# Placing the retention mixer's closing output transposes relative to the start of the out-projection

A Trainium2 kernel in Tile, reviewed for correctness before it was run.

## The reference

~~~python
import jax, jax.numpy as jnp
from jax import lax
import numpy as np
D_MODEL = 1024
BATCH = 1
SEQ = 1024
DEPTH = 2
DEC_BATCH = 1
DEC_SEQ = 32
PAST_LEN = 256
CHUNK = 64
N_MIXERS = 2
N_RET_LAYERS = (DEPTH + 1) // 2
N_GLA_LAYERS = DEPTH // 2
RET_HEADS = 4
RET_DK = D_MODEL // RET_HEADS
RET_DV = 2 * D_MODEL // RET_HEADS
RET_QK = RET_HEADS * RET_DK
RET_V = RET_HEADS * RET_DV
ROPE_BASE = 10000.0
GLA_HEADS = 4
GLA_DK = D_MODEL // 2 // GLA_HEADS
GLA_DV = D_MODEL // GLA_HEADS
GLA_QK = GLA_HEADS * GLA_DK
GLA_V = GLA_HEADS * GLA_DV
GLA_GATE_RANK = 16
GLA_TAU = 16.0
D_FF = 2816
CONV_W = 3
EPS = 1e-6
kernel_name = "hybrid_retention_gla_convffn_step"
def rmsnorm(x, g):
    xf = x.astype(jnp.float32)
    y = xf * lax.rsqrt(jnp.mean(xf * xf, axis=-1, keepdims=True) + EPS)
    return (y * g.astype(jnp.float32)).astype(x.dtype)
def rotary(x, pos):
    half = x.shape[-1] // 2
    inv = ROPE_BASE ** (-jnp.arange(half, dtype=jnp.float32) / half)
    ang = pos.astype(jnp.float32)[:, None] * inv[None, :]
    cos = jnp.cos(ang)[None, :, None, :]
    sin = jnp.sin(ang)[None, :, None, :]
    x1, x2 = x[..., :half], x[..., half:]
    return jnp.concatenate([x1 * cos - x2 * sin, x1 * sin + x2 * cos], axis=-1)
def run_chunked(step, S0, seqs):
    T = seqs[0].shape[1]
    if T <= CHUNK:
        return step(S0, seqs)
    n = T // CHUNK
    def to_chunks(a):
        return jnp.moveaxis(a.reshape((a.shape[0], n, CHUNK) + a.shape[2:]), 1, 0)
    S, out = lax.scan(step, S0, tuple(to_chunks(a) for a in seqs))
    out = jnp.moveaxis(out, 0, 1)
    return S, out.reshape((out.shape[0], T) + out.shape[3:])
def retention_chunk(S, xs, log_gamma):
    q, k, v = xs
    L = q.shape[1]
    idx = jnp.arange(L, dtype=jnp.float32)
    diff = idx[:, None] - idx[None, :]
    lg = log_gamma[:, None, None]
    decay = jnp.where(diff[None] >= 0.0, jnp.exp(lg * jnp.maximum(diff, 0.0)[None]), 0.0)
    scores = jnp.einsum('bihd,bjhd->bhij', q, k) * decay[None]
    intra = jnp.einsum('bhij,bjhe->bihe', scores, v)
    q_dec = jnp.exp(log_gamma[:, None] * (idx[None, :] + 1.0))
    cross = jnp.einsum('bihd,hi,bhde->bihe', q, q_dec, S)
    k_dec = jnp.exp(log_gamma[:, None] * (L - 1.0 - idx[None, :]))
    S_new = jnp.exp(log_gamma * L)[None, :, None, None] * S + jnp.einsum('bjhd,hj,bjhe->bhde', k, k_dec, v)
    return S_new, intra + cross
def retention_mixer(h, S0, pos, w_in, gn_g, w_out):
    B, T, _ = h.shape
    proj = h @ w_in
    q, k, v, g = jnp.split(proj, [RET_QK, 2 * RET_QK, 2 * RET_QK + RET_V], axis=-1)
    q = rotary(q.astype(jnp.float32).reshape(B, T, RET_HEADS, RET_DK), pos)
    k = rotary(k.astype(jnp.float32).reshape(B, T, RET_HEADS, RET_DK), pos) * (RET_DK ** -0.5)
    v = v.astype(jnp.float32).reshape(B, T, RET_HEADS, RET_DV)
    log_gamma = jnp.log1p(-jnp.exp2(-5.0 - jnp.arange(RET_HEADS, dtype=jnp.float32)))
    step = lambda S, xs: retention_chunk(S, xs, log_gamma)
    S, o = run_chunked(step, S0.astype(jnp.float32), (q, k, v))
    mu = jnp.mean(o, axis=-1, keepdims=True)
    var = jnp.mean(jnp.square(o - mu), axis=-1, keepdims=True)
    o = (o - mu) * lax.rsqrt(var + EPS) * gn_g.astype(jnp.float32)[None, None]
    o = o.reshape(B, T, RET_V).astype(h.dtype)
    return (jax.nn.silu(g) * o) @ w_out, S
def gla_chunk(S, xs):
    q, k, v, lg = xs
    L = q.shape[1]
    b = jnp.cumsum(lg, axis=1)
    causal = jnp.tril(jnp.ones((L, L), dtype=bool))
    expo = b[:, :, None] - b[:, None, :]
    expo = jnp.where(causal[None, :, :, None, None], expo, -jnp.inf)
    A = jnp.einsum('bihd,bjhd,bijhd->bhij', q, k, jnp.exp(expo))
    intra = jnp.einsum('bhij,bjhe->bihe', A, v)
    cross = jnp.einsum('bihd,bhde->bihe', q * jnp.exp(b), S)
    bL = b[:, -1]
    S_new = jnp.exp(bL)[..., None] * S + jnp.einsum('bjhd,bjhe->bhde', k * jnp.exp(bL[:, None] - b), v)
    return S_new, intra + cross
def gla_mixer(h, S0, w_in, w_a2, b_a, norm_g, w_out):
    B, T, _ = h.shape
    proj = h @ w_in
    q, k, v, r, a = jnp.split(proj, [GLA_QK, 2 * GLA_QK, 2 * GLA_QK + GLA_V, 2 * GLA_QK + 2 * GLA_V], axis=-1)
    q = q.astype(jnp.float32).reshape(B, T, GLA_HEADS, GLA_DK)
    k = k.astype(jnp.float32).reshape(B, T, GLA_HEADS, GLA_DK) * (GLA_DK ** -0.5)
    v = v.astype(jnp.float32).reshape(B, T, GLA_HEADS, GLA_DV)
    lg = jax.nn.log_sigmoid((a @ w_a2 + b_a).astype(jnp.float32)) / GLA_TAU
    lg = lg.reshape(B, T, GLA_HEADS, GLA_DK)
    S, o = run_chunked(gla_chunk, S0.astype(jnp.float32), (q, k, v, lg))
    o = o * lax.rsqrt(jnp.mean(o * o, axis=-1, keepdims=True) + EPS) * norm_g.astype(jnp.float32)[None, None]
    o = o.reshape(B, T, GLA_V).astype(h.dtype)
    return (jax.nn.silu(r) * o) @ w_out, S
def conv_ffn(h, conv_state, w_up, conv_w, conv_b, w_down):
    u = h @ w_up
    T = u.shape[1]
    ext = jnp.concatenate([conv_state.astype(u.dtype), u], axis=1)
    c = conv_b + ext[:, 0:T] * conv_w[0]
    for j in range(1, CONV_W):
        c = c + ext[:, j:j + T] * conv_w[j]
    gate, val = jnp.split(c, 2, axis=-1)
    return (jax.nn.silu(gate) * val) @ w_down, ext[:, T:]
def trunk(x, pos, ret_states, gla_states, conv_states,
          norm_mix, norm_ffn, norm_final,
          ret_w_in, ret_gn_g, ret_w_out,
          gla_w_in, gla_w_a2, gla_b_a, gla_norm_g, gla_w_out,
          ffn_w_up, ffn_conv_w, ffn_conv_b, ffn_w_down):
    new_ret, new_gla, new_conv = [], [], []
    for i in range(DEPTH):
        h = rmsnorm(x, norm_mix[i])
        j = i // N_MIXERS
        if i % N_MIXERS == 0:
            y, S = retention_mixer(h, ret_states[j], pos, ret_w_in[j], ret_gn_g[j], ret_w_out[j])
            new_ret.append(S)
        else:
            y, S = gla_mixer(h, gla_states[j], gla_w_in[j], gla_w_a2[j], gla_b_a[j], gla_norm_g[j], gla_w_out[j])
            new_gla.append(S)
        x = x + y
        h = rmsnorm(x, norm_ffn[i])
        y, cs = conv_ffn(h, conv_states[i], ffn_w_up[i], ffn_conv_w[i], ffn_conv_b[i], ffn_w_down[i])
        new_conv.append(cs)
        x = x + y
    return rmsnorm(x, norm_final), jnp.stack(new_ret), jnp.stack(new_gla), jnp.stack(new_conv)
def setup_inputs(seed: int = 0) -> dict:
    key = jax.random.key(seed)
    ks = jax.random.split(key, 24)
    nrm = lambda k, shape, s: jax.random.normal(k, shape, dtype=jnp.float32) * s
    D = D_MODEL
    return {
        "x_prompt": nrm(ks[0], (BATCH, SEQ, D), 1.0),
        "x_sample": nrm(ks[1], (DEC_BATCH, DEC_SEQ, D), 1.0),
        "state_ret": nrm(ks[2], (N_RET_LAYERS, DEC_BATCH, RET_HEADS, RET_DK, RET_DV), 0.5),
        "state_gla": nrm(ks[3], (N_GLA_LAYERS, DEC_BATCH, GLA_HEADS, GLA_DK, GLA_DV), 0.5),
        "cache_conv": nrm(ks[4], (DEPTH, DEC_BATCH, CONV_W - 1, 2 * D_FF), 1.0),
        "norm_mix": 1.0 + nrm(ks[5], (DEPTH, D), 0.02),
        "norm_ffn": 1.0 + nrm(ks[6], (DEPTH, D), 0.02),
        "norm_final": 1.0 + nrm(ks[7], (D,), 0.02),
        "ret_w_in": nrm(ks[8], (N_RET_LAYERS, D, 2 * RET_QK + 2 * RET_V), D ** -0.5),
        "ret_gn_g": 1.0 + nrm(ks[9], (N_RET_LAYERS, RET_HEADS, RET_DV), 0.02),
        "ret_w_out": nrm(ks[10], (N_RET_LAYERS, RET_V, D), RET_V ** -0.5),
        "gla_w_in": nrm(ks[11], (N_GLA_LAYERS, D, 2 * GLA_QK + 2 * GLA_V + GLA_GATE_RANK), D ** -0.5),
        "gla_w_a2": nrm(ks[12], (N_GLA_LAYERS, GLA_GATE_RANK, GLA_QK), GLA_GATE_RANK ** -0.5),
        "gla_b_a": nrm(ks[13], (N_GLA_LAYERS, GLA_QK), 0.01),
        "gla_norm_g": 1.0 + nrm(ks[14], (N_GLA_LAYERS, GLA_HEADS, GLA_DV), 0.02),
        "gla_w_out": nrm(ks[15], (N_GLA_LAYERS, GLA_V, D), GLA_V ** -0.5),
        "ffn_w_up": nrm(ks[16], (DEPTH, D, 2 * D_FF), D ** -0.5),
        "ffn_conv_w": nrm(ks[17], (DEPTH, CONV_W, 2 * D_FF), CONV_W ** -0.5),
        "ffn_conv_b": nrm(ks[18], (DEPTH, 2 * D_FF), 0.01),
        "ffn_w_down": nrm(ks[19], (DEPTH, D_FF, D), D_FF ** -0.5),
    }
def reference(x_prompt, x_sample, state_ret, state_gla, cache_conv,
              norm_mix, norm_ffn, norm_final,
              ret_w_in, ret_gn_g, ret_w_out,
              gla_w_in, gla_w_a2, gla_b_a, gla_norm_g, gla_w_out,
              ffn_w_up, ffn_conv_w, ffn_conv_b, ffn_w_down):
    weights = (norm_mix, norm_ffn, norm_final,
               ret_w_in, ret_gn_g, ret_w_out,
               gla_w_in, gla_w_a2, gla_b_a, gla_norm_g, gla_w_out,
               ffn_w_up, ffn_conv_w, ffn_conv_b, ffn_w_down)
    B = x_prompt.shape[0]
    ret0 = jnp.zeros((N_RET_LAYERS, B, RET_HEADS, RET_DK, RET_DV), jnp.float32)
    gla0 = jnp.zeros((N_GLA_LAYERS, B, GLA_HEADS, GLA_DK, GLA_DV), jnp.float32)
    conv0 = jnp.zeros((DEPTH, B, CONV_W - 1, 2 * D_FF), x_prompt.dtype)
    pos_p = jnp.arange(x_prompt.shape[1], dtype=jnp.int32)
    y_prompt, ret_p, gla_p, conv_p = trunk(x_prompt, pos_p, ret0, gla0, conv0, *weights)
    pos_s = PAST_LEN + jnp.arange(x_sample.shape[1], dtype=jnp.int32)
    y_sample, ret_s, gla_s, conv_s = trunk(x_sample, pos_s, state_ret, state_gla, cache_conv, *weights)
    return (y_prompt, y_sample, ret_p, ret_s, gla_p, gla_s, conv_p, conv_s)
_drawn_inputs = setup_inputs
def setup_inputs(seed=0):
    import zlib
    import numpy as np
    out = dict(_drawn_inputs(seed))
    spreads = {}
    factors = {'norm_final': 2.859,
     'ret_gn_g': 3.52,
     'gla_b_a': 8.0,
     'gla_norm_g': 6.459,
     'ffn_conv_b': 5.482}
    for name, (base, spread) in spreads.items():
        noise = np.random.default_rng([zlib.crc32(name.encode()), seed]).standard_normal(out[name].shape)
        drawn = base * np.exp(spread * noise) if base else spread * noise
        out[name] = __import__('jax').numpy.asarray(drawn.astype(out[name].dtype))
    for name, factor in factors.items():
        out[name] = (out[name] * factor).astype(out[name].dtype)
    return out
~~~

## The kernel before

This version passed the check below.

Parts that the change does not touch are left out, as marked.

~~~python
from contextlib import ExitStack
import numpy as np
import concourse.bass as bass
import concourse.tile as tile
from concourse import mybir
from concourse._compat import with_exitstack
F32 = mybir.dt.float32
F32R = mybir.dt.float32r
U32 = mybir.dt.uint32
AF = mybir.ActivationFunctionType
ALU = mybir.AluOpType
PSUM = bass.MemoryType.PSUM
P = 128
D = 1024
KT = 8
TP = 1024
TS = 32
T = TP + TS
PAST = 256
CH = [(0, 352), (352, 352), (704, 352)]
TH = 264
CQ = [(c * TH, TH) for c in range(4)]
CM = [(0, 384), (384, 384), (768, 288)]
RH, RDK, RDV = 4, 256, 512
GH, GDK, GDV = 4, 128, 256
NF = 22
NUP = 44
EPS = 1e-6
TAU = 16.0
LEVELS = (64, 32, 16, 8, 4, 2, 1)
LOW = (8, 4, 2, 1)
GAMMA = [1.0 - 2.0 ** (-5 - h) for h in range(RH)]
def minors(c):
    c0, n = CM[c]
    out = []
    o = 0
    while o < n:
        ln = min(128, n - o)
        out.append((o, c0 + o, ln))
# ... lines 40 to 42 left out
def trunk_kernel(ctx: ExitStack, tc: tile.TileContext, io):
    nc = tc.nc
    V, S, G, PE = nc.vector, nc.scalar, nc.gpsimd, nc.tensor
    def pool(name, bufs=1, **kw):
        return tc.tile_pool(name=name, bufs=bufs, reuse_waits="tile", **kw)
# ... lines 48 to 51 left out
    def const(name, shape, dt=F32, pl=None):
        t = (pl or cp).tile(shape, dt, tag=name, name=name)
        nc.sync.dma_start(t, io[name])
        return t
    def order(ins, after):
        tc.add_manual_dep(ins.ins, after.ins.name,
# ... lines 58 to 60 left out
    XA = bp.tile([P, 2 * KT * T], F32R, tag="XA", name="XA")
    xh, xl = [XA[:, j * KT * T:(j + 1) * KT * T].rearrange("p (k t) -> p k t", k=KT) for j in range(2)]
    R = bp.tile([P, T], F32, tag="R", name="R")
    rc = bp.tile([P, 12], F32, tag="rc", name="rc")
    gcol = const("gcol", [P, 5, KT])
    ones = cp.tile([P, P], F32, tag="ones", name="ones")
# ... lines 67 to 71 left out
    def raw_tile(name):
        return wp.tile([P, D], F32, tag="raw", name=name, bufs=3)
    def w_tile(name):
        return wp.tile([P, D], F32R, tag="w", name=name, bufs=10)
    def load_w(src, dst=None, after=None):
# ... lines 77 to 81 left out
        if after is not None:
            for a, b in zip(ins, after):
                if b is not None:
                    order(a, b)
        return hi, lo
    ahead = {}
# ... lines 88 to 90 left out
    def weights(*key):
        return ahead.pop(key) if key in ahead else load_w(io[key[0]][key[1:]])
    def proj(ps, w, c0, n):
        hi, lo = w
# ... lines 95 to 102 left out
    def sumsq(ss, kt, src, n, on_dve=False):
# ... lines 104 to 113 left out
        else:
            sq = nps[0].tile([P, 384], F32, tag="sq", name=f"sq{uid()}", bufs=sqb[0])
# ... lines 116 to 125 left out
    def rsqrt(r_, t_, m_):
# ... lines 127 to 129 left out
        else:
            order(S.activation(t_, m_, AF.Ln), table[0])
            last_r[0] = S.activation(r_, t_, AF.Exp, scale=-0.5)
            order(last_r[0], table[0])
        V.tensor_tensor(t_, r_, r_, op=ALU.mult)
        V.scalar_tensor_tensor(t_, t_, -0.5, m_, op0=ALU.mult, op1=ALU.mult)
        V.scalar_tensor_tensor(r_, t_, 1.5, r_, op0=ALU.add, op1=ALU.mult)
    def rms_a(ss, c, ps, again=False, after=None):
# ... lines 138 to 142 left out
        for m in range(3):
            for s_ in ss:
                mm = PE.matmul(ps[:, m:m + 1], s_[:, m * P:m * P + P], ones[:, 0:1],
                               start=s_ is ss[0], stop=s_ is ss[-1])
                if after is not None:
                    order(mm, after)
        tm = nps[0].tile([P, 2, 3], F32, tag="tm", name=f"tm{i}", bufs=2)
        m_, t_ = tm[:, 0], tm[:, 1]
# ... lines 151 to 153 left out
        dg = nps[0].tile([P, 3, P], F32, tag="dg", name=f"dg{i}", bufs=1)
        V.tensor_tensor(dg, ident.unsqueeze(1).to_broadcast([P, 3, P]),
                        r_.unsqueeze(2).to_broadcast([P, 3, P]), op=ALU.mult)
        return dg
# ... lines 158 to 167 left out
    def ln_exp_table(after):
        table[0] = S.preload_act_table_set("natural_log_exp_and_others")
        if after is not None:
            order(table[0], after)
    def rms_row(ss, c0, n, ps, after=None, join=False):
        i = uid()
# ... lines 174 to 177 left out
        for j, s_ in enumerate(ss):
            mm = PE.matmul(ps, ones, s_[:, :n], start=j == 0, stop=j == len(ss) - 1)
            if after is not None:
                order(mm, after)
        m_ = nps[0].tile([P, 384], F32, tag="dg", name=f"rm{i}", bufs=1)[:, :n]
        t_ = nps[0].tile([P, 384], F32, tag="sq", name=f"rt{i}", bufs=2)[:, :n]
# ... lines 184 to 186 left out
    def new_ss(depth=1):
        return [nps[0].tile([P, 384], F32, tag="ss", name=f"ss{uid()}", bufs=2 * depth) for _ in range(2)]
    def sample_x(pl):
        xs = pl.tile([P, KT, P], F32R, tag="xs", name=f"xs{uid()}")
# ... lines 191 to 221 left out
    ORD = (1, 2, 6, 5, 7, 4, 3)
    FIRST = {(0, 1): (1, 2, 5, 6, 7, 4, 3), (1, 0): (1, 2, 6, 4, 5, 7, 3)}
# ... lines 224 to 243 left out
    def seven(X, wsrc, sm, snap_room, begin, put, first):
# ... lines 245 to 273 left out
        def product(f, s, i, after):
# ... lines 275 to 285 left out
            for kt in range(4):
# ... lines 287 to 289 left out
                if after is not None and kt == 0:
                    order(mm, after)
                PE.matmul(ps, wh[:, k], x[:, 1, kt], start=False, stop=False, skip_group_check=True)
                mm = PE.matmul(ps, wl[:, k], x[:, 0, kt], start=False, stop=kt == 3, skip_group_check=True)
# ... lines 294 to 315 left out
    ident = cp.tile([P, P], F32, tag="ident", name="ident")
    def ones_ident():
        nc.sync.dma_start(ident, io["ident"])
    gk = []
    def gla_constants(gp):
        ba = gp.tile([P, GH], F32, tag="ba", name="ba")
        smask = gp.tile([P, 384], F32, tag="smask", name="smask")
        dmask = gp.tile([P, P], F32, tag="dmask", name="dmask")
        lmask = gp.tile([P, 4, P // 2], U32, tag="lmask", name="lmask")
        wa = gp.tile([P, KT, 32], F32R, tag="wa", name="wa")
        w2s = gp.tile([96, GH * GDK], F32R, tag="w2s", name="w2s")
        gk.extend([ba, smask, dmask, lmask, wa, w2s])
        nc.sync.dma_start(ba, io["ba"])
        nc.sync.dma_start(smask, io["smask"])
# ... lines 330 to 340 left out
    def retention():
        es = ExitStack()
        qkp = es.enter_context(pool("qkp"))
        XP = XA.rearrange("p (c f j k t) -> p c f j k t", c=4, f=2, j=2, k=4)
# ... lines 345 to 347 left out
        def qk_tile():
            return qkp.tile([P, 2, 2, TH], F32, tag="qk", name=f"qk{uid()}", bufs=4)
        cs = es.enter_context(pool("cs", side="right")).tile([P, 2 * T], F32, tag="cs", name="cs")
# ... lines 351 to 356 left out
        root = S.preload_act_table_set("sqrt_and_others")
        order(root, last_silu[0])
        pp = es.enter_context(pool("rps", space=PSUM))
        ra = es.enter_context(pool("ra", side="right"))
        rb = es.enter_context(pool("rb", side="right"))
        rp = es.enter_context(pool("rp", side="right"))
        def rsm(name):
            return pp.tile([P, 512], F32, tag="sm", name=name, bufs=2)
        def split_state(st):
            i = uid()
            sh = rp.tile([P, 2, RDV], F32R, tag="Sh", name=f"Sh{i}", bufs=2)
            sl = rp.tile([P, 2, RDV], F32R, tag="Sl", name=f"Sl{i}", bufs=2)
# ... lines 369 to 371 left out
        xs = rp.tile([P, KT, P], F32R, tag="xs", name="xsr")
        def value_weights(h):
            dst = [None] * 3 + [[rb.tile([P, D], F32R, tag="wx", name=f"wx{uid()}", bufs=2) for _ in range(2)]]
# ... lines 375 to 378 left out
        for h in range(RH):
            wv, qk = wvs.pop(h), qks.pop(h)
            qks[h + 1] = []
            st, norms = None, (norms if h else [])
            qs = rp.tile([P, 2, 2, TS], F32, tag="qs", name=f"qs{uid()}", bufs=2)
            def before(m):
                i = uid()
                t0 = m * P
                L = P if m < 8 else TS
# ... lines 388 to 395 left out
                if samp:
                    s_in = rp.tile([P, 2, RDV], F32, tag="Si", name=f"S{i}")
                    nc.sync.dma_start(s_in, io["state_ret"][h].rearrange("(d p) e -> p d e", p=P))
                sg = ra.tile([P, 4, P], F32, tag="sg", name=f"sg{i}", bufs=3)[:, :, :L]
                nc.sync.dma_start(sg, io["scr_sg"][4 * h:4 * h + 4, :, t0:t0 + L].rearrange("e p t -> p e t"))
                pss = pp.tile([P, 512], F32, tag="sm", name=f"pss{i}", bufs=2)
# ... lines 402 to 404 left out
                pm = ra.tile([P, P], F32, tag="pm", name=f"pm{i}", bufs=2)
                V.tensor_tensor(pm[:L, :L], pss[:L, :L], rmask[:L, h, :L], op=ALU.mult)
                ph = ra.tile([P, P], F32R, tag="ph", name=f"ph{i}", bufs=2)
                if samp:
                    stack_left(ph[:, :L], pm[:L, :L], 1.0)
                else:
                    pl = ra.tile([P, P], F32R, tag="pl", name=f"pl{i}", bufs=2)
                    S.copy(ph, pm)
                    V.tensor_tensor(pl, pm, ph.bitcast(F32), op=ALU.subtract)
                pk = pp.tile([P, 2, P], F32, tag="sm", name=f"pk{i}", bufs=2)
                for d in range(2):
                    PE.transpose(pk[:L, d], kv[:, d, off:off + L], ident)
                kh = ra.tile([P, 2, P], F32R, tag="kh", name=f"kh{i}", bufs=2)
                kd = rcol[:L, h, li:li + 1]
                if samp:
                    stack_left(kh, pk[:L], kd)
                else:
                    kl = ra.tile([P, 2, P], F32R, tag="kl", name=f"kl{i}", bufs=2)
# ... lines 423 to 429 left out
                psv = pp.tile([P, RDV], F32, tag="v", name=f"psv{i}")
# ... lines 431 to 433 left out
                value_rows(psv, wpart, t0, xs, x_at)
                while norms and not samp:
                    norms.pop(0)(rsm)
                vh = ra.tile([P, RDV], F32R, tag="vh", name=f"vh{i}", bufs=2)
                if samp:
                    stack_v(vh, psv, None)
                else:
                    vl = ra.tile([P, RDV], F32R, tag="vl", name=f"vl{i}", bufs=2)
# ... lines 442 to 455 left out
            def after(ctx):
                nonlocal st, last_root
                m, i, t0, L, samp, li, s_in, sg, qv, off, ph, pl, kh, kl, vh, vl = ctx
                if m == 8:
                    st = s_in
                cross = st is not None
                if cross:
                    sh, sl = split_state(st)
                    qh = ra.tile([P, 2, P], F32R, tag="qh", name=f"qh{i}", bufs=2)
                    ql = ra.tile([P, 2, P], F32R, tag="ql", name=f"ql{i}", bufs=1)
                    S.copy(qh[:, :, :L], qv[:, :, off:off + L])
                    V.tensor_tensor(ql[:, :, :L], qv[:, :, off:off + L], qh[:, :, :L].bitcast(F32),
                                    op=ALU.subtract)
                po = pp.tile([P, RDV], F32, tag="out", name=f"po{i}")
                if cross:
                    for d in range(2):
                        PE.matmul(po[:L], qh[:, d, :L], sh[:, d], start=d == 0, stop=False)
                        PE.matmul(po[:L], ql[:, d, :L], sh[:, d], start=False, stop=False)
                        PE.matmul(po[:L], qh[:, d, :L], sl[:, d], start=False, stop=False)
                pu = pp.tile([P, 2, RDV], F32, tag="pj", name=f"pu{i}", bufs=2)
                if samp:
                    PE.matmul(po[:L], ph[:, :L], vh, start=False, stop=True)
                    for d in range(2):
                        PE.matmul(pu[:, d], kh[:, d], vh, start=True, stop=True)
                else:
                    PE.matmul(po, ph, vh, start=not cross, stop=False)
                    PE.matmul(po, pl, vh, start=False, stop=False)
                    PE.matmul(po, ph, vl, start=False, stop=True)
                    for d in range(2):
                        PE.matmul(pu[:, d], kh[:, d], vh, start=True, stop=False)
                        PE.matmul(pu[:, d], kl[:, d], vh, start=False, stop=False)
                        PE.matmul(pu[:, d], kh[:, d], vl, start=False, stop=True)
                sn = rp.tile([P, 2, RDV], F32, tag="S", name=f"Sn{i}", bufs=2)
                if cross:
                    V.scalar_tensor_tensor(sn, st, float(GAMMA[h] ** L), pu, op0=ALU.mult, op1=ALU.add)
                else:
                    S.copy(sn, pu)
                st = sn
                if m >= 7:
                    dst = io["o_ret_p"] if m == 7 else io["o_ret_s"]
                    nc.sync.dma_start(dst[h].rearrange("(d p) e -> p d e", p=P), sn)
                bs = rp.tile([P, 6], F32, tag="bs", name=f"bs{i}", bufs=2)
                mv = rp.tile([P, 2], F32, tag="mv", name=f"mv{i}", bufs=2)
                ab = rp.tile([P, 4], F32, tag="ab", name=f"ab{i}", bufs=2)
                V.bn_stats(bs[:L], po[:L])
                V.bn_aggr(mv[:L], bs[:L])
                V.tensor_scalar(ab[:L, 0:1], mv[:L, 1:2], rcol[:L, h, 3:4], EPS,
                                op0=ALU.mult, op1=ALU.add)
                last_root = S.activation(ab[:L, 1:2], ab[:L, 0:1], AF.Sqrt)
                order(last_root, root)
                V.reciprocal(ab[:L, 1:2], ab[:L, 1:2])
                V.tensor_tensor(ab[:L, 2:3], ab[:L, 1:2], rcol[:L, h, 2:3], op=ALU.mult)
                V.scalar_tensor_tensor(ab[:L, 3:4], mv[:L, 0:1], -1.0, ab[:L, 2:3],
                                       op0=ALU.mult, op1=ALU.mult)
                on = rp.tile([P, RDV], F32, tag="on", name=f"on{i}", bufs=2)
                S.activation(on[:L, :RDV], po[:L], AF.Identity, scale=ab[:L, 2:3], bias=ab[:L, 3:4])
                def norm(sm, i=i, on=on, L=L, t0=t0, h=h, sg=sg):
                    pt = sm(f"pt{i}").rearrange("p (e t) -> p e t", e=4)
                    for e in range(4):
                        PE.transpose(pt[:, e, :L], on[:L, e * P:e * P + P], ident[:L, :L])
                    ot = rp.tile([P, 4, P], F32, tag="ot", name=f"ot{i}", bufs=2)
                    V.tensor_tensor(ot[:, :, :L], pt[:, :, :L], sg, op=ALU.mult)
                    nc.sync.dma_start(scr_o[0][4 * h:4 * h + 4, :, t0:t0 + L].rearrange("e p t -> p e t"),
                                      ot[:, :, :L])
                norms.append(norm)
            for m in range(7):
                after(before(m))
            ctx = before(7), before(8)
            for c_ in ctx:
                after(c_)
        for f in norms:
            f(rsm)
        ln_exp_table(last_root)
        es.close()
    def ret_in(XP, qk_tile, cs, decays):
        es = ExitStack()
        cos, sin = cs[:, :T], cs[:, T:]
        pp = es.enter_context(pool("rin", space=PSUM))
        gp = es.enter_context(pool("rgp", side="right"))
        XC = es.enter_context(pool("xc", side="right")).tile([P, 24 * TH], F32R, tag="XC", name="XC")
        AR = es.enter_context(pool("ari", side="right")).tile([P, 24 * TH], F32, tag="ARi", name="ARi")
        ln_exp_table(None)
        def sm(name):
            return pp.tile([P, 512], F32, tag="ps", name=f"{name}{uid()}", bufs=8)
        first = ExitStack()
        spare = first.enter_context(pool("sp", side="right")).tile([P, 24 * TH], F32, tag="sp", name="sp")
        xr = [a[:, o * TH:(o + 8) * TH].rearrange("p (k t) -> p k t", k=KT)
              for a, o in ((spare, 0), (AR, 0), (AR, 8), (AR, 16))]
        X = [{1: XP[:, 2 * s, 0], 2: XP[:, 2 * s, 1], 5: XP[:, 2 * s + 1, 0], 3: XP[:, 2 * s + 1, 1]}
             for s in range(2)]
        def more(s, tile_):
            X[s].update(zip((6, 7, 4), [tile_[:, o * 8 * TH:(o + 1) * 8 * TH].rearrange(
                "p (j k t) -> p j k t", j=2, k=4) for o in range(3)]))
        more(0, XC)
        room = rooms(u=(AR, [0, 8 * TH, 12 * TH], 4 * TH), sn=(AR, [o * TH for o in (4, 5, 6, 7, 16, 17)], TH),
                     ts=ring(18 * TH, 4 * TH, 1, AR))
        def fetch(c, per):
            for kt in range(0, KT, per):
                nc.sync.dma_start(xr[c][:, kt:kt + per], io["xP"][:, c, kt:kt + per])
        w0 = {}
        fetch(0, 2)
        def pair(kt, c):
            for k in (kt, kt + 1):
                a = xr[c][:, k]
                V.scalar_tensor_tensor(a, a, gcol[:, 0, k:k + 1], R[:, c * TH:c * TH + TH],
                                       op0=ALU.mult, op1=ALU.mult)
            h, l_ = [XP[:, c, kt // 4, j, kt % 4:kt % 4 + 2] for j in range(2)]
            S.copy(h, xr[c][:, kt:kt + 2])
            V.tensor_tensor(l_, xr[c][:, kt:kt + 2], h.bitcast(F32), op=ALU.subtract)
        def squares(c):
            per = 2 if c == 0 else 4
            sq = spare[:, (8 + c % 2 * 8) * TH:(16 + c % 2 * 8) * TH].rearrange("p (k t) -> p k t", k=KT)
            for kt in range(0, KT, per):
                ins = S.activation(sq[:, kt:kt + per], xr[c][:, kt:kt + per], AF.Square)
                if c == 0 and kt:
                    V.tensor_tensor(sq[:, 0:2], sq[:, 0:2], sq[:, kt:kt + 2], op=ALU.add)
            return sq, KT if c else 2, ins
        def row(c, sq, n, after):
            ps = sm("pn")[:, :TH]
            for i in range(n):
                mm = PE.matmul(ps, ones, sq[:, i], start=i == 0, stop=i == n - 1)
                if after is not None:
                    order(mm, after)
            V.tensor_scalar(sq[:, 0], ps, 1.0 / D, EPS, op0=ALU.mult, op1=ALU.add)
            rsqrt(R[:, c * TH:c * TH + TH], sq[:, 1], sq[:, 0])
        def parts(c):
            for kt in range(0, KT, 2):
                pair(kt, c)
# ... lines 584 to 614 left out
        U = {}
# ... lines 616 to 622 left out
        def store(f, s):
            u = U.pop((f, s))
            j, h = units[f]
            if j != "g":
# ... lines 627 to 630 left out
                return
            order(silu(u), last_r[0])
            for d in range(2):
                S.activation(u[:, d], u[:, d], AF.Copy, scale=gn[:, 2 * h + d:2 * h + d + 1])
# ... lines 635 to 675 left out
        more(1, es.enter_context(pool("xd", side="right")).tile([P, 24 * TH], F32R, tag="XD", name="XD"))
# ... lines 677 to 681 left out
        for _, s, k in sorted(seq):
# ... lines 683 to 688 left out
            if s == 1 and i in (2, 5) and f and turns:
                c, j = turns.pop(0)
                ts = room("ts")[:, :2 * TH].rearrange("p (j t) -> p j t", j=2)
                rotate(qk0[c][:, j], ts, c, TH)
# ... lines 693 to 698 left out
    def gla(closers):
# ... lines 700 to 703 left out
        def t384(pl, tag, dt=F32, bufs=2, w=384):
            return pl.tile([P, w], dt, tag=tag, name=f"{tag}_{uid()}", bufs=bufs)
# ... lines 706 to 743 left out
        def weigh(h, c, bqk):
            b, q, k = bqk
            c0, n = CM[c]
            X = {}
# ... lines 748 to 770 left out
            eL = g2.tile([P, 3], F32, tag="eL", name=f"eL{uid()}", bufs=2)
# ... lines 772 to 779 left out
        def scores(h, c, w):
# ... lines 781 to 783 left out
            pa = pp.tile([P, 3, P], F32, tag="lv", name=f"pa{uid()}", bufs=2)
# ... lines 785 to 792 left out
            A = t384(g1, "A", bufs=1)
# ... lines 794 to 797 left out
            for li, s in enumerate(LOW):
                pl = pp.tile([P, 3, P], F32, tag="lv", name=f"pl{uid()}", bufs=2)
# ... lines 800 to 803 left out
                for m0, m1, L in groups:
                    M, B = m1 - m0, L // (2 * s)
# ... lines 806 to 810 left out
            pkt = pp.tile([P, 3, P], F32, tag="lv", name=f"pkt{uid()}", bufs=2)
            for mi, (o, t0, L) in enumerate(mins):
                PE.transpose(pkt[:L, mi], kd[:, o:o + L], ident)
            Ahv, Alv, khv, klv = [t384(g2, t, F32R, 2).rearrange("p (m i) -> p m i", i=P)
                                  for t in ("Ah", "Al", "kh", "kl")]
# ... lines 816 to 829 left out
        def mix(h, c, u):
# ... lines 831 to 842 left out
            else:
                oraw = g2.tile([P, 3, GDV], F32, tag="oraw", name=f"oraw{uid()}", bufs=2)
            ss = g2.tile([P, 3, 4], F32, tag="gss", name=f"gss{uid()}", bufs=2)
            vs = {}
            def split_state(st, tag):
                sh = g2.tile([P, GDV], F32R, tag=f"gSh{tag}", name=f"gSh{uid()}", bufs=1 if tag else 2)
                sl = g2.tile([P, GDV], F32R, tag=f"gSl{tag}", name=f"gSl{uid()}", bufs=1)
# ... lines 850 to 852 left out
            if c == 2:
                st = g2.tile([P, GDV], F32, tag="gSi", name=f"gS{uid()}")
                nc.sync.dma_start(st, io["state_gla"][h])
                s_in = st, *split_state(st, "i")
            def value(mi):
                o, t0, L = mins[mi]
                m = t0 // P
                pv = pp.tile([P, GDV], F32, tag="v", name=f"pv{uid()}", bufs=2)
# ... lines 861 to 864 left out
                vh = g2.tile([P, GDV], F32R, tag="vh", name=f"vh{uid()}", bufs=3)
# ... lines 866 to 869 left out
                vl = g2.tile([P, GDV], F32R, tag="vl", name=f"vl{uid()}", bufs=3)
# ... lines 871 to 874 left out
            def attend(mi):
# ... lines 876 to 882 left out
                pu = pp.tile([P, GDV], F32, tag="ou", name=f"ouu{uid()}", bufs=2)
# ... lines 884 to 889 left out
                sn = g2.tile([P, GDV], F32, tag="gS", name=f"gS{uid()}", bufs=2)
# ... lines 891 to 898 left out
                po = pp.tile([P, GDV], F32, tag="ou", name=f"ou{uid()}", bufs=2)
# ... lines 900 to 930 left out
            def store(lv, room):
                for e in range(2):
                    pt = lv("pt")[:, :3 * P].rearrange("p (m i) -> p m i", m=3)
                    for mi, (o, t0, L) in enumerate(mins):
                        PE.transpose(pt[:, mi, :L], oraw[:L, mi, e * P:e * P + P], ident[:L, :L])
                    ot = room()
                    S.copy(ot[:, :n], pt.rearrange("p m i -> p (m i)")[:, :n])
                    nc.sync.dma_start(scr_o[1][2 * h + e, :, c0:c0 + n], ot[:, :n])
            return finish, store
        asb = g1.tile([96, T], F32R, tag="asb", name="asb")
        p00 = qk_products(0, 0)
        def lv(name):
            return pp.tile([P, 3, P], F32, tag="lv", name=f"{name}{uid()}", bufs=2).rearrange("p m t -> p (m t)")
        run_tails(lv)
        def expln(*a, **kw):
            order(S.activation(*a, **kw), table[0])
        for f in closers:
            f()
        g2 = es.enter_context(pool("g2", side="right"))
        q00 = qk_out(0, p00)
        def gates_in(c):
            c0, n = CM[c]
            ps = pp.tile([P, 512], F32, tag="pj", name=f"pa{c0}", bufs=2)
            for kt in range(KT):
                PE.matmul(ps[:32, :n], wa[:, kt], xh[:, kt, c0:c0 + n], start=kt == 0, stop=False)
                PE.matmul(ps[:32, :n], wa[:, kt], xl[:, kt, c0:c0 + n], start=False, stop=kt == KT - 1)
            ar = g1.tile([32, GH * GDK], F32, tag="asr", name=f"asr{c0}")
            V.tensor_tensor(ar[:, :n], ps[:32, :n], R[:32, c0:c0 + n], op=ALU.mult)
            S.copy(asb[0:32, c0:c0 + n], ar[:, :n])
            S.copy(asb[64:96, c0:c0 + n], ar[:, :n])
            V.tensor_tensor(asb[32:64, c0:c0 + n], ar[:, :n], asb[0:32, c0:c0 + n].bitcast(F32),
                            op=ALU.subtract)
        units = [(h, c) for h in range(GH) for c in range(3)]
        gates_in(0)
        b00 = gate(*units[0])
        gates_in(1)
        gates_in(2)
        w = weigh(*units[0], (b00, *q00))
        xs = sample_x(g2)
        store = None
        for i, u in enumerate(units):
            nxt = units[i + 1] if i + 1 < len(units) else None
            if nxt:
                p = project(*nxt)
            if store:
                store[0]()
            sc = scores(*u, w)
            if store:
                store[1](lv, lambda: t384(g2, "ot"))
            store = mix(*u, sc)
            if nxt:
                w = weigh(*nxt, p)
        store[0]()
        tails.append(lambda sm: store[1](sm, lambda: w_tile(f"ot{uid()}").bitcast(F32)))
        es.close()
    scr_h = io["scr_h"]
    tails = []
    def run_tails(sm):
        while tails:
            tails.pop()(sm)
    def later(todo, k):
        for _ in range(min(k, len(todo))):
            todo.pop(0)()
    class Down:
        def __init__(self, nk, wsrc, hsrc, chunks, res, sm, keep, hold):
            self.nk, self.wsrc, self.hsrc, self.chunks, self.res, self.sm = nk, wsrc, hsrc, chunks, res, sm
            self.hw = max(n for _, n in chunks)
            self.keep, self.hold, self.kept, self.ops = keep, hold, {}, {}
        def early(self, kt):
            c0, n = self.chunks[0]
            hr = raw_tile(f"he{uid()}")[:, :n]
            nc.sync.dma_start(hr, self.hsrc(kt)[:, c0:c0 + n])
            h = w_tile(f"hs{uid()}")
            S.copy(h[:, :n], hr)
            V.tensor_tensor(h[:, 512:512 + n], hr, h[:, :n].bitcast(F32), op=ALU.subtract)
            self.ops[0, kt] = load_w(self.wsrc(kt)), (h, h[:, 512:])
        def load(self, c, kt):
            if (c, kt) in self.ops:
                return
            c0, n = self.chunks[c]
            if kt not in self.keep:
                w = load_w(self.wsrc(kt))
            else:
                if kt not in self.kept:
                    self.kept[kt] = load_w(self.wsrc(kt), self.room("kw"))
                w = self.kept[kt]
            hr = self.room("hr")[:, :n]
            nc.sync.dma_start(hr, self.hsrc(kt)[:, c0:c0 + n])
            hh, hl = self.room("hh"), self.room("hl")
            S.copy(hh[:, :n], hr)
            V.tensor_tensor(hl[:, :n], hr, hh[:, :n].bitcast(F32), op=ALU.subtract)
            self.ops[c, kt] = w, (hh, hl)
        def run(self, room, evict, norm_a, norm_b, done, nxt=()):
            self.room = room
            nk, sm, keep = self.nk, self.sm, self.keep
            todo, ss, last = [], None, None
            for c, (c0, n) in enumerate(self.chunks):
                xr = room("xr")[:, :KT * n].rearrange("p (k t) -> p k t", k=KT)
                if c:
                    nc.sync.dma_start(xr, self.res[:, :, c0:c0 + n])
                prev, ss = ss, new_ss()
                kts = list(range(nk))
                if c:
                    kts = list(keep) + [k for k in kts if k not in keep]
                J = self.hold
                ps, dg = {}, [None]
                def mm(i, nt):
                    if nt not in ps:
                        ps[nt] = sm("pd")
                    k = slice(nt * P, nt * P + P)
                    w, h = self.ops[c, kts[i]]
                    o = ps[nt][:, :n]
                    PE.matmul(o, w[0][:, k], h[0][:, :n], start=i == 0, stop=False)
                    PE.matmul(o, w[0][:, k], h[1][:, :n], start=False, stop=False)
                    self.last_mm = PE.matmul(o, w[1][:, k], h[0][:, :n], start=False, stop=i == nk - 1)
                for i, kt in enumerate(kts):
                    self.load(c, kt)
                    if c == 0 and i == 3:
                        run_tails(sm)
                        nc.sync.dma_start(xr, self.res[:, :, c0:c0 + n])
                    if c == len(self.chunks) - 1 and i == nk - 3:
                        preload(*nxt)
                    if c == 0 and i < 2:
                        if i == 0:
                            ps.update({nt: sm("pd") for nt in range(KT)})
                            continue
                        for nts in ((2, 4, 5, 6, 7), (3, 0, 1)):
                            for k in range(2):
                                for nt in nts:
                                    mm(k, nt)
                        continue
                    if prev is None or i > J:
                        for nt in range(KT):
                            mm(i, nt)
                            if i == nk - 1:
                                evict(c, nt, xr[:, nt], ps[nt][:, :n], ss)
                        later(todo, 2 if nk > 8 else 3)
                        continue
                    later(todo, 2 if nk > 8 else 3)
                    if i < J:
                        for nt in range(KT - 1):
                            mm(i, nt)
                        if i == J - 1:
                            dg[0] = norm_a(c - 1, prev)
                    else:
                        first = 5 if norm_b else 3
                        for nt in range(first):
                            mm(i, nt)
                        if norm_b:
                            norm_b(c - 1, dg[0])
                        for k in range(J):
                            mm(k, KT - 1)
                        for nt in range(first, KT):
                            mm(i, nt)
                        todo.extend(done(c - 1, last))
                last = xr
            return ss, todo, xr
    def ffn_up(l, X, todo, fc, sm, early, after):
        cw, cc, cst, room = fc
        U = {}
        def put(f, j, s, half, op, t, b):
            u = U[f][:, j]
            t0 = (2 * s + half) * TH
            parts = [(2 + t0, 0, TH)] if t0 + TH <= TP else [(2 + t0, 0, TP - t0), (TP + 4, TP - t0, TS)]
            for d, o, n in parts:
                V.tensor_tensor(u[:, d:d + n], t[:, o:o + n], b[:, o:o + n], op=op)
        def begin(f, s):
            if s == 0:
                u = U[f] = room("u").rearrange("p (j t) -> p j t", j=2)
                G.memset(u[:, :, 0:2], 0.0)
                for j in range(2):
                    G.tensor_copy(u[:, j, TP + 2:TP + 4], cc[:, j * NF + f])
        weight_sums, product = seven(X, lambda f: (io["w_up"][l, f], io["w_up"][l, NF + f]), sm,
                                     lambda: room("sn"), begin, put, FIRST)
        def conv(f):
            u, c = U.pop(f), room("c").rearrange("p (j t) -> p j t", j=2)
            for j in range(2):
                nt = j * NF + f
                uj, cj = u[:, j], c[:, j]
                G.tensor_copy(cst[:, nt, 0:2], uj[:, TP:TP + 2])
                G.tensor_copy(cst[:, nt, 2:4], uj[:, T + 2:T + 4])
                S.activation(cj, uj[:, 2:T + 4], AF.Identity, scale=cw[:, nt, 2:3], bias=cw[:, nt, 3:4])
                V.scalar_tensor_tensor(cj, uj[:, 1:T + 3], cw[:, nt, 1:2], cj, op0=ALU.mult, op1=ALU.add)
                V.scalar_tensor_tensor(cj, uj[:, 0:T + 2], cw[:, nt, 0:1], cj, op0=ALU.mult, op1=ALU.add)
                if j == 0:
                    order(silu(cj), last_r[0])
            V.tensor_tensor(c[:, 0], c[:, 0], c[:, 1], op=ALU.mult)
            nc.sync.dma_start(scr_h[f, :, 0:TP], c[:, 0, 0:TP])
# ... lines 1119 to 1123 left out
        for n, (_, s, k) in enumerate(sorted(seq)):
# ... lines 1125 to 1131 left out
            if n == 3:
                todo.pop(0)(mm)
                later(todo, len(todo))
            if s == 1 and i == 6:
# ... lines 1136 to 1147 left out
    def second(l, scr, wg, wo, gncol, ntile, nxt):
# ... lines 1149 to 1154 left out
        def sm(name):
            return pp.tile([P, 512], F32, tag="ps", name=f"{name}{uid()}", bufs=8)
        cw = fp.tile([P, NUP, 4], F32, tag="cw", name=f"cw{l}")
        nc.sync.dma_start(cw, io["convp"][l])
        cc = fp.tile([P, NUP, 2], F32, tag="cc", name=f"cc{l}")
        nc.sync.dma_start(cc, io["cache"][l])
        cst = fp.tile([P, NUP, 4], F32, tag="cst", name=f"cst{l}")
        HR = fp.tile([P, 6 * TH], F32, tag="hr", name=f"HR{l}")
        ear = ExitStack()
        AR = ear.enter_context(pool(f"ar{l}", side="right")).tile([P, 16 * TH + 4 * (T + 4)], F32, tag="AR", name=f"AR{l}")
        if wg:
            gn = fp.tile([P, ntile], F32, tag="gn", name=f"gn{l}")
# ... lines 1167 to 1182 left out
        with pool(f"xh{l}") as xhp, pool(f"xb{l}") as xbp:
            XH = xhp.tile([P, 16 * TH], F32R, tag="XH", name=f"XH{l}")
            XB = xbp.tile([P, 32 * TH], F32R, tag="XB", name=f"XB{l}")
            X = x_room([(XB, 0), (XB, 1), (XB, 2), (XB, 3), (XH, 0), (XH, 1)])
# ... lines 1187 to 1218 left out
            uroom = rooms(u=(AR, [16 * TH, 16 * TH + 2 * (T + 4)], 2 * (T + 4)), sn=ring(0, TH, 6, HR),
                          c=ring(0, 2 * (T + 2), 1, AR))
            ffn_up(l, X, todo, (cw, cc, cst, uroom), sm, down.early, d1.last_mm)
        def second_room(dp):
            rest = rooms(xr=ring(0, KT * 384, 2, AR), hr=ring(0, 384, 4, HR), sq=ring(KT * 768, 384, 6, AR))
            def room(name):
                if name == "kw":
                    v = dp.tile([P, 2, D], F32R, tag="kw", name=f"kw{uid()}", bufs=3)
                    return v[:, 0], v[:, 1]
                if name in ("hh", "hl"):
                    return dp.tile([P, 384], F32R, tag=name, name=f"{name}{uid()}", bufs=6)
# ... lines 1230 to 1243 left out
        with pool("db") as dp:
            def evict(c, nt, a, ps, ss):
# ... lines 1246 to 1251 left out
                held.append(rest)
                while held and (c < 2 or nt == KT - 1):
                    held.pop(0)()
            ss, todo, xr = down.run(second_room(dp), evict,
                                    lambda c, ss: rms_a(ss, c, sm("pn")), lambda c, dg: rms_b(dg, c, sm("pr")),
                                    lambda c, xr: [], nxt)
        def tail(sm):
            rms_b(rms_a(ss, 2, sm("pn"), True), 2, sm("pr"))
        tails.append(tail)
        ear.close()
        es.close()
# ... lines 1263 to 1306 left out
def _constants():
# ... lines 1308 to 1324 left out
    c["rcol"] = rcol.astype(f)
    c["ident"] = np.eye(P, dtype=f)
    j, q = i[:, None], i[None, :]
    def level(s):
# ... lines 1329 to 1377 left out
_OUTS = {
# ... lines 1379 to 1385 left out
_SCRATCH = {"scr_q": (RH - 1, 4, P, 2, 2, TH), "scr_sg": (16, P, T),
            "scr_or": (16, P, T), "scr_og": (8, P, T), "scr_h": (NF, P, T), "scr_x": (P, KT, T)}
def kernel(**inputs):
# ... lines 1389 to 1393 left out
    for name, a in arrays.items():
        io[name] = nc.dram_tensor(name, a.shape, mybir.dt.from_np(a.dtype), kind="ExternalInput").ap()
    for name, shape in _OUTS.items():
        io[name] = nc.dram_tensor(name, shape, F32, kind="ExternalOutput").ap()
    for name, shape in _SCRATCH.items():
        io[name] = nc.dram_tensor(name, shape, F32, kind="Internal").ap()
# ... lines 1400 to 1415 left out
~~~

## The change

The last retention head leaves two normalisations, for the final prompt block and the sample block, whose PE transposes wait on a long Vector/Scalar chain. The change collects those transposes in `late` and orders them behind the first batch of out-projection matmuls. Those matmuls have operands loaded early and use PSUM banks that are already free. TensorE should then work through the projection instead of standing at the transposes; the arithmetic is unchanged.

~~~diff
--- before.py
+++ after.py
@@ -510,22 +510,23 @@
                 on = rp.tile([P, RDV], F32, tag="on", name=f"on{i}", bufs=2)
                 S.activation(on[:L, :RDV], po[:L], AF.Identity, scale=ab[:L, 2:3], bias=ab[:L, 3:4])
                 def norm(sm, i=i, on=on, L=L, t0=t0, h=h, sg=sg):
                     pt = sm(f"pt{i}").rearrange("p (e t) -> p e t", e=4)
-                    for e in range(4):
-                        PE.transpose(pt[:, e, :L], on[:L, e * P:e * P + P], ident[:L, :L])
+                    turned = [PE.transpose(pt[:, e, :L], on[:L, e * P:e * P + P], ident[:L, :L])
+                              for e in range(4)]
                     ot = rp.tile([P, 4, P], F32, tag="ot", name=f"ot{i}", bufs=2)
                     V.tensor_tensor(ot[:, :, :L], pt[:, :, :L], sg, op=ALU.mult)
                     nc.sync.dma_start(scr_o[0][4 * h:4 * h + 4, :, t0:t0 + L].rearrange("e p t -> p e t"),
                                       ot[:, :, :L])
+                    return turned
                 norms.append(norm)
             for m in range(7):
                 after(before(m))
             ctx = before(7), before(8)
             for c_ in ctx:
                 after(c_)
         for f in norms:
-            f(rsm)
+            late.extend(f(rsm))
         ln_exp_table(last_root)
         es.close()
     def ret_in(XP, qk_tile, cs, decays):
         es = ExitStack()
@@ -983,9 +984,9 @@
         store[0]()
         tails.append(lambda sm: store[1](sm, lambda: w_tile(f"ot{uid()}").bitcast(F32)))
         es.close()
     scr_h = io["scr_h"]
-    tails = []
+    tails, late = [], []
     def run_tails(sm):
         while tails:
             tails.pop()(sm)
     def later(todo, k):
@@ -1057,8 +1058,10 @@
                         for nts in ((2, 4, 5, 6, 7), (3, 0, 1)):
                             for k in range(2):
                                 for nt in nts:
                                     mm(k, nt)
+                            while late:
+                                order(late.pop(), self.last_mm)
                         continue
                     if prev is None or i > J:
                         for nt in range(KT):
                             mm(i, nt)
~~~

## The check

The check is the build for the chip, then a run in the instruction-level simulator with its race detector on. The run must end, and the outputs must be finite and agree with the reference within bounds. The ways it can end:

A. it passes
B. a data race: two accesses to the same memory (SBUF, PSUM or DRAM) that nothing orders, a PSUM bank conflict among them
C. a semaphore race: a wait that different increments can meet, or an increment or clear that is not ordered with a wait and can change what the wait sees
D. deadlock or hang: instructions wait on each other for ever, whether the build finds the cycle, the simulator stops, or the run times out
E. NaN or inf turns up in an output or on the way
F. wrong values: finite, but they differ from the reference by more than the check allows
G. a read of memory that was never written or still holds another tile's data, or an access out of bounds
H. the build refuses the kernel: no space, an operand or instruction that the hardware rules do not allow, or a check of the builder such as low-precision accumulation
I. the chip stops the program with an error

## The review, before the run

**Which instructions move.** `before(m)` drains `norms` unless `samp`, so after head 3 only the norms of m=7 and m=8 remain. `late` therefore holds 2 × 4 = 8 transposes. `while late` empties it in the first `Down.run` that reaches c=0, i=1, so later runs see an empty list. `self.last_mm` is set by then, because the loop follows a full `nts` pass.

**Edge direction (highest risk).** The visible `order` calls hold a later instruction behind an earlier one. Here an instruction traced earlier waits for one traced later. This is legal only if nothing the first batch needs depends on these transposes. The batch is (2,4,5,6,7) × k=0,1 × 3 = 30 matmuls, and the edge points at the last of them.

**PSUM banks.** In `rps`, by order of first use, `sm` takes two banks (0,1), `v` one (2), `out` one (3), and `pj` 2 × 2 banks (4–7). That is all eight; the Trainium skill's PSUM page gives 2 KiB per bank. The following pool has eight `ps` slots over the same banks.
- The two pending `pt` tiles need `sm`, banks 0 and 1.
- If `ps[nt]` lands on bank nt, the first batch needs only `v` and `pj`. These are freed by `stack_v` and the `sn` evacuation, neither of which needs a transpose.
- Banks 3, 0, 1 come in the second batch, which the edge does not include. The chain is batch one → transposes → `V.tensor_tensor(ot…)` → banks 0,1 → batch two, with no cycle.
- Placing the loop after both batches would close a cycle. It sits inside `for nts`, so it fires after the first.

The doubt is slot choice. A slot is given at first write, and the first writes run 2,4,5,6,7,3,0,1. A blind hand-out from slot 0 would put nt=2 on bank 0, behind `pt`, and the build would report a deadlock. The existing 5/3 split matches the `v`+`pj` and `out`+`sm` banks exactly. It only makes sense if the first five can start while `sm` is busy, which argues for the harmless mapping. The allocator must also accept a `ps` tile before the older pool's last `pt` is written; `reuse_waits="tile"` points that way.

**SBUF.** `on`, `ot` and `sg` now live longer in right-side pools that `AR` and others reuse. A cycle would need batch-one operands in that space. `Down.early` puts h and weights in `raw` and `w`, both from the persistent `wp`. Two early tiles need 6 of the 10 `w` slots, freed by value matmuls that do not wait on the transposes. The call for `d1` is in omitted lines, so this is inferred. Loads from i=2 on may wait for the late tiles, but batch one does not need them.

**DRAM.** The late stores write `scr_o[0][12:16, :, 896:1056]`. Batch one reads rows 0 and 1 of the first token chunk, which is disjoint. No load feeding batch one waits on those stores.

**Races.** Transposes and matmuls share TensorE, so the edge needs no new semaphore. `V.tensor_tensor` still waits for the transposes as data, and a reused bank waits for the tile's release. No explicit semaphore count changes.

**Values and reads.** Each transpose keeps its source, destination and `ident[:L, :L]`. For L=32 only `[:, :, :L]` is read, as before. `late.pop()` reverses only the order in which edges are added. `norm` now returns the list; the drain inside `before` ignores it. `PE.transpose` must return an instruction handle as `PE.matmul` does, which is likely.

**Least trusted place:** the bank given to the first five `ps` tiles while both `pt` tiles are still unwritten.

A 0.61, B 0.01, C 0.01, D 0.32, E 0.005, F 0.01, G 0.015, H 0.015, I 0.005

Forecast: A

## The result

The version deadlocked.

~~~text
DeadlockException: Deadlock detected!
Tile whi365_7545 (needed by I-7547, InstTensorCopy from kernel.py::81) is waiting for a slot of tag 'w' of pool 'wp' (bufs=10); all of that tag's slots are held by hs339_6948, hs342_6959, whi340_6953, whi343_6964, whi363_7478, whi364_7511, wlo340_6954, wlo343_6965, wlo363_7479, wlo364_7512.
Tile raw368_7638 (needed by I-7639, InstDMACopy from kernel.py::79) is waiting for a slot of tag 'raw' of pool 'wp' (bufs=3); all of that tag's slots are held by raw365_7543, raw366_7576, raw367_7607.
If the tiles on a line above must be live at the same time, raise bufs= for their tag or give some of them another tag.
  line 1403, in kernel: with tile.TileContext(nc) as tc:
~~~

## The repair

A later version passed the same check. Against the failing version:

~~~diff
--- before.py
+++ after.py
@@ -447,91 +447,98 @@
                     d1s[0].early(0)
                     d1s[0].early(1)
                 if m == 2 and h == 0:
                     for j in range(4):
                         for f in range(2):
                             S.copy(xs[:, 4 * f:4 * f + 4, j * TS:j * TS + TS].rearrange("p k (c t) -> p k c t", c=4),
                                    XP[:, :, f, j // 3, :, TH - 8:TH].rearrange("p c k t -> p k c t").bitcast(F32))
                 return (m, i, t0, L, samp, li, s_in, sg, qv, off, ph, None if samp else pl, kh,
                         None if samp else kl, vh, None if samp else vl)
-            def after(ctx):
-                nonlocal st, last_root
+            def output(ctx):
+                nonlocal last_root
                 m, i, t0, L, samp, li, s_in, sg, qv, off, ph, pl, kh, kl, vh, vl = ctx
-                if m == 8:
-                    st = s_in
-                cross = st is not None
+                old = s_in if samp else st
+                cross = old is not None
                 if cross:
-                    sh, sl = split_state(st)
+                    sh, sl = split_state(old)
                     qh = ra.tile([P, 2, P], F32R, tag="qh", name=f"qh{i}", bufs=2)
                     ql = ra.tile([P, 2, P], F32R, tag="ql", name=f"ql{i}", bufs=1)
                     S.copy(qh[:, :, :L], qv[:, :, off:off + L])
                     V.tensor_tensor(ql[:, :, :L], qv[:, :, off:off + L], qh[:, :, :L].bitcast(F32),
                                     op=ALU.subtract)
                 po = pp.tile([P, RDV], F32, tag="out", name=f"po{i}")
                 if cross:
                     for d in range(2):
                         PE.matmul(po[:L], qh[:, d, :L], sh[:, d], start=d == 0, stop=False)
                         PE.matmul(po[:L], ql[:, d, :L], sh[:, d], start=False, stop=False)
                         PE.matmul(po[:L], qh[:, d, :L], sl[:, d], start=False, stop=False)
-                pu = pp.tile([P, 2, RDV], F32, tag="pj", name=f"pu{i}", bufs=2)
                 if samp:
                     PE.matmul(po[:L], ph[:, :L], vh, start=False, stop=True)
-                    for d in range(2):
-                        PE.matmul(pu[:, d], kh[:, d], vh, start=True, stop=True)
                 else:
                     PE.matmul(po, ph, vh, start=not cross, stop=False)
                     PE.matmul(po, pl, vh, start=False, stop=False)
                     PE.matmul(po, ph, vl, start=False, stop=True)
-                    for d in range(2):
-                        PE.matmul(pu[:, d], kh[:, d], vh, start=True, stop=False)
-                        PE.matmul(pu[:, d], kl[:, d], vh, start=False, stop=False)
-                        PE.matmul(pu[:, d], kh[:, d], vl, start=False, stop=True)
-                sn = rp.tile([P, 2, RDV], F32, tag="S", name=f"Sn{i}", bufs=2)
-                if cross:
-                    V.scalar_tensor_tensor(sn, st, float(GAMMA[h] ** L), pu, op0=ALU.mult, op1=ALU.add)
-                else:
-                    S.copy(sn, pu)
-                st = sn
-                if m >= 7:
-                    dst = io["o_ret_p"] if m == 7 else io["o_ret_s"]
-                    nc.sync.dma_start(dst[h].rearrange("(d p) e -> p d e", p=P), sn)
                 bs = rp.tile([P, 6], F32, tag="bs", name=f"bs{i}", bufs=2)
                 mv = rp.tile([P, 2], F32, tag="mv", name=f"mv{i}", bufs=2)
                 ab = rp.tile([P, 4], F32, tag="ab", name=f"ab{i}", bufs=2)
                 V.bn_stats(bs[:L], po[:L])
                 V.bn_aggr(mv[:L], bs[:L])
                 V.tensor_scalar(ab[:L, 0:1], mv[:L, 1:2], rcol[:L, h, 3:4], EPS,
                                 op0=ALU.mult, op1=ALU.add)
                 last_root = S.activation(ab[:L, 1:2], ab[:L, 0:1], AF.Sqrt)
                 order(last_root, root)
                 V.reciprocal(ab[:L, 1:2], ab[:L, 1:2])
                 V.tensor_tensor(ab[:L, 2:3], ab[:L, 1:2], rcol[:L, h, 2:3], op=ALU.mult)
                 V.scalar_tensor_tensor(ab[:L, 3:4], mv[:L, 0:1], -1.0, ab[:L, 2:3],
                                        op0=ALU.mult, op1=ALU.mult)
                 on = rp.tile([P, RDV], F32, tag="on", name=f"on{i}", bufs=2)
                 S.activation(on[:L, :RDV], po[:L], AF.Identity, scale=ab[:L, 2:3], bias=ab[:L, 3:4])
                 def norm(sm, i=i, on=on, L=L, t0=t0, h=h, sg=sg):
                     pt = sm(f"pt{i}").rearrange("p (e t) -> p e t", e=4)
-                    turned = [PE.transpose(pt[:, e, :L], on[:L, e * P:e * P + P], ident[:L, :L])
-                              for e in range(4)]
+                    for e in range(4):
+                        PE.transpose(pt[:, e, :L], on[:L, e * P:e * P + P], ident[:L, :L])
                     ot = rp.tile([P, 4, P], F32, tag="ot", name=f"ot{i}", bufs=2)
                     V.tensor_tensor(ot[:, :, :L], pt[:, :, :L], sg, op=ALU.mult)
                     nc.sync.dma_start(scr_o[0][4 * h:4 * h + 4, :, t0:t0 + L].rearrange("e p t -> p e t"),
                                       ot[:, :, :L])
-                    return turned
                 norms.append(norm)
+            def update(ctx):
+                nonlocal st
+                m, i, t0, L, samp, li, s_in, sg, qv, off, ph, pl, kh, kl, vh, vl = ctx
+                old = s_in if samp else st
+                pu = pp.tile([P, 2, RDV], F32, tag="pj", name=f"pu{i}", bufs=2)
+                if samp:
+                    for d in range(2):
+                        PE.matmul(pu[:, d], kh[:, d], vh, start=True, stop=True)
+                else:
+                    for d in range(2):
+                        PE.matmul(pu[:, d], kh[:, d], vh, start=True, stop=False)
+                        PE.matmul(pu[:, d], kl[:, d], vh, start=False, stop=False)
+                        PE.matmul(pu[:, d], kh[:, d], vl, start=False, stop=True)
+                sn = rp.tile([P, 2, RDV], F32, tag="S", name=f"Sn{i}", bufs=2)
+                if old is not None:
+                    V.scalar_tensor_tensor(sn, old, float(GAMMA[h] ** L), pu, op0=ALU.mult, op1=ALU.add)
+                else:
+                    S.copy(sn, pu)
+                st = sn
+                if m >= 7:
+                    dst = io["o_ret_p"] if m == 7 else io["o_ret_s"]
+                    nc.sync.dma_start(dst[h].rearrange("(d p) e -> p d e", p=P), sn)
             for m in range(7):
-                after(before(m))
+                ctx = before(m)
+                output(ctx)
+                update(ctx)
             ctx = before(7), before(8)
-            for c_ in ctx:
-                after(c_)
+            for f in (output, update):
+                for a in ctx:
+                    f(a)
         for f in norms:
-            late.extend(f(rsm))
+            f(rsm)
         ln_exp_table(last_root)
         es.close()
     def ret_in(XP, qk_tile, cs, decays):
         es = ExitStack()
         cos, sin = cs[:, :T], cs[:, T:]
         pp = es.enter_context(pool("rin", space=PSUM))
         gp = es.enter_context(pool("rgp", side="right"))
         XC = es.enter_context(pool("xc", side="right")).tile([P, 24 * TH], F32R, tag="XC", name="XC")
         AR = es.enter_context(pool("ari", side="right")).tile([P, 24 * TH], F32, tag="ARi", name="ARi")
@@ -979,19 +986,19 @@
             if store:
                 store[1](lv, lambda: t384(g2, "ot"))
             store = mix(*u, sc)
             if nxt:
                 w = weigh(*nxt, p)
         store[0]()
         tails.append(lambda sm: store[1](sm, lambda: w_tile(f"ot{uid()}").bitcast(F32)))
         es.close()
     scr_h = io["scr_h"]
-    tails, late = [], []
+    tails = []
     def run_tails(sm):
         while tails:
             tails.pop()(sm)
     def later(todo, k):
         for _ in range(min(k, len(todo))):
             todo.pop(0)()
     class Down:
         def __init__(self, nk, wsrc, hsrc, chunks, res, sm, keep, hold):
             self.nk, self.wsrc, self.hsrc, self.chunks, self.res, self.sm = nk, wsrc, hsrc, chunks, res, sm
@@ -1053,20 +1060,18 @@
                         preload(*nxt)
                     if c == 0 and i < 2:
                         if i == 0:
                             ps.update({nt: sm("pd") for nt in range(KT)})
                             continue
                         for nts in ((2, 4, 5, 6, 7), (3, 0, 1)):
                             for k in range(2):
                                 for nt in nts:
                                     mm(k, nt)
-                            while late:
-                                order(late.pop(), self.last_mm)
                         continue
                     if prev is None or i > J:
                         for nt in range(KT):
                             mm(i, nt)
                             if i == nk - 1:
                                 evict(c, nt, xr[:, nt], ps[nt][:, :n], ss)
                         later(todo, 2 if nk > 8 else 3)
                         continue
                     later(todo, 2 if nk > 8 else 3)
~~~

## Which parts matter

Each of these was run through the same check:

- only the part of the repair at lines 484 to 496 (from `for d in range(2):`) of the failing version: deadlocked, as before
- the repair without its part at lines 475 to 479 (from `pu = pp.tile([P, 2, RDV], F32, tag="pj", name=f"pu{i}", bufs=2)`) of the failing version: passed the check
- the repair without its part at lines 514 to 515 (from `turned = [PE.transpose(pt[:, e, :L], on[:L, e * P:e * P + P], ident[:L`) of the failing version: passed the check
- the repair without its part at lines 988 to 1063 (from `tails, late = [], []`) of the failing version: passed the check

## Why

**The fault.** The fault is the set of edges made by `order(late.pop(), self.last_mm)`, fed by `late.extend(f(rsm))`. In code order, the last eight output transposes of the retention come first. The first out-projection batch `(2, 4, 5, 6, 7)` comes later, then the batch `(3, 0, 1)`, then the loads for the remaining `kt`. The edges make the earlier transposes wait for the last matmul of the later first batch. If anything that batch needs is freed only after those transposes, the wait closes on itself.

**What the tool shows.** In the printed code the name `hs` is written only in `early`, which takes three `w` tiles per call: one `hs` and a `whi`/`wlo` pair. `hs339`, pair 340, `hs342` and pair 343 are therefore two `early` calls, six of the ten `w` slots. Pairs 363 and 364 hold the other four.

In code order, the six early tiles are written before the transposes, and `whi365_7545` is wanted later. The early tiles are last read by `mm(k, nt)` for `nt` 3, 0, 1, so none of the six slots is released before the second batch. All six are still held, so that batch never finished. `raw368_7638` waits for a slot that `raw365_7543`, `raw366_7576` and `raw367_7607` hold; the copy of `raw365_7543` into `whi365_7545` has no slot.

The `w` and `raw` lines are thus the backlog, not the loop's cause. Batch one reads only early operands, which already have slots. A larger `bufs=` should only let more loads pile up (not run).

**Where the loop closes.** The message does not print this link. It lists no tile waiting for a slot of `sm` or `ps`, so the missing wait is probably of another kind. It fits memory that passes from a closed pool to a new one.

The likely place is PSUM:
- The two pending `pt` tiles need both `sm` banks of `rps`, and the eight `ps` tiles reuse the same eight banks.
- A tile gets its slot at its first write, and the first writes run 2, 4, 5, 6, 7, 3, 0, 1.
- If slots are handed out in that order, `nt` 2 and 4 land on banks 0 and 1, where the `pt` tiles belong if tags are laid out in order of first use.
- Batch one then waits for `pt`'s release, and `pt`'s transposes wait for batch one.

The evidence does not settle this mapping, nor does it exclude another shared resource.

**What the runs decide.** The version before the change is the failing one without the collection and the edges, and it passed. The list comprehension issues the same four transposes in the same order, so the edges are what deadlocks.

In the repair, `f(rsm)` in place of `late.extend(f(rsm))` leaves `late` empty. That removes the backward wait itself, so it is a cure and does not merely silence the check.

- Keeping `turned` passed.
- Keeping `late` and its `while` loop passed, since the list is then never filled.
- Keeping the `pu` tile and the sample `pu` matmuls in `output` passed.
- Applying only the part at lines 484 to 496, with the edges still there, deadlocked as before.

The split into `output` and `update` reorders work around the last two blocks, and the passing version before the change did without it. A one-line repair should be `f(rsm)` in place of `late.extend(f(rsm))`. That line alone on the failing version was not run.

## On a chip

No program reaches a chip, because the build stops while scheduling. The message reports slot waits that the build's scheduler could not meet; the Trainium skill's page "Debugging Trainium Hangs" lists an unsatisfiable set of dependencies as a cause of kernel hangs, but whether the same order issued by hand would hang is not settled (not run).

## The review in hindsight

The review found the backward edge, counted the eight transposes and the six early `w` tiles, and described a deadlock in its least trusted place, but chose A.

The step that most likely went wrong is "It only makes sense if the first five can start while `sm` is busy, which argues for the harmless mapping." It took the 5/3 split as evidence that `ps[nt]` sits on bank `nt`. The earlier version could not prove that. There the transposes were free to run, so a `ps` tile landing on an `sm` bank would have cost only a delay.

The code offered a check. `ps.update({nt: sm("pd") for nt in range(KT)})` only declares the tiles; the first writes come from `mm` in the order 2, 4, 5, 6, 7, 3, 0, 1, and a slot is given at the first write. The review itself noted that handing out slots in that order puts `nt` 2 on bank 0.

The second assumption was that a `ps` tile could be placed before the older pool's last `pt` was written, resting on the name `reuse_waits="tile"` alone. With two unproved allocator properties needed for a pass, D deserved more than 0.32.

## What to carry to other kernels

When a manual edge makes an instruction wait for one that comes later in the code, list every resource that the later one, and everything it waits for, needs, including memory taken over from a closed pool, and show that none of it is freed only after the earlier instruction. A passing version without the edge does not settle the slot mapping, because a shared slot would be only a delay there. In a deadlock message over slots, ask which readers would release the holders and why they have not run, before raising `bufs=`.
